# A change to a kernel

A Trainium2 kernel in raw Bass. Each change is traced through the code before it is run; then its result is given, and at the end why.

## The inputs

From the reference program:

~~~python
D_MODEL = 1024
BATCH = 1
SEQ = 2048
DEPTH = 1
DEC_BATCH = 8
DEC_SEQ = 1
PAST_LEN = 4096
PAGE_SIZE = 128
N_META = 16
D_MIX = D_MODEL
D_ATT = D_MIX // 2
D_RNN = D_MIX - D_ATT
HEAD_DIM = 64
N_ATT_HEADS = D_ATT // HEAD_DIM
N_RNN_BLOCKS = 8
RNN_BLOCK = D_RNN // N_RNN_BLOCKS
RNN_CONV = 4
RG_C = 8.0
D_FF = 11 * D_MODEL // 4
FFN_CONV = 3
Q_BLOCK = 128
EPS = 1e-6
ATT_SCALE = HEAD_DIM ** -0.5
FORGET_BIAS_LO = 2.0
FORGET_BIAS_HI = 6.0
D_IN = 3 * D_ATT + N_ATT_HEADS + 2 * D_RNN
SPLIT_IDX = (D_ATT, 2 * D_ATT, 3 * D_ATT, 3 * D_ATT + N_ATT_HEADS, 3 * D_ATT + N_ATT_HEADS + D_RNN)
kernel_name = 'fox_rglru_hymba_decode_step'
~~~

The reference program's inputs, by name, type and shape:

~~~text
x_prompt: float32 [1, 2048, 1024]
x_sample: float32 [8, 1, 1024]
cache_k: float32 [1, 320, 128, 8, 64]
cache_v: float32 [1, 320, 128, 8, 64]
cache_logf: float32 [1, 320, 128, 8]
state_rnn_h: float32 [1, 8, 512]
state_rnn_conv: float32 [1, 8, 3, 512]
state_ffn_conv: float32 [1, 8, 2, 2816]
page_table: int32 [8, 32]
meta_tokens: float32 [16, 1024]
norm_mix: float32 [1, 1024]
w_in: float32 [1, 1024, 2568]
b_forget: float32 [1, 8]
rnn_conv_w: float32 [1, 4, 512]
rnn_conv_b: float32 [1, 512]
w_rg_a: float32 [1, 8, 64, 64]
b_rg_a: float32 [1, 512]
w_rg_x: float32 [1, 8, 64, 64]
b_rg_x: float32 [1, 512]
rg_lambda: float32 [1, 512]
norm_att_out: float32 [1, 512]
norm_rnn_out: float32 [1, 512]
w_out: float32 [1, 1024, 1024]
norm_ffn: float32 [1, 1024]
w_ffn_up: float32 [1, 1024, 5632]
ffn_conv_w: float32 [1, 3, 2816]
ffn_conv_b: float32 [1, 2816]
w_ffn_down: float32 [1, 2816, 1024]
norm_final: float32 [1024]
~~~

## The kernel

This version passes the check below. Parts that the changes do not touch are left out, as marked.

~~~python
from contextlib import ExitStack
import numpy as np
import concourse.bass as bass
from concourse import mybir
F32 = mybir.dt.float32
F32R = mybir.dt.float32r
BF16 = mybir.dt.bfloat16
I32 = mybir.dt.int32
ALU = mybir.AluOpType
ACT = mybir.ActivationFunctionType
AX = mybir.AxisListType
P = 128
DM = 1024
KC = DM // P
DATT = 512
DRNN = 512
NH = 8
HD = 64
# ... lines 19 to 30 left out
TPR = NMETA + SEQ
NS = 8
TP = 2080
NB = 5
BW = TP // NB
# ... lines 36 to 38 left out
QW = HB // 2
LASTP = TPR - (NB - 1) * BW
PAGES = 32
DEN_W = 43
NPG = NS * PAGES
# ... lines 44 to 50 left out
BIG = -1e30
def inner_landed(f):
    return 16 * (f // NGR) + 16 + (32 * 4 * NS + 16 if f % NGR >= 3 else 0)
class Steps:
    def __init__(self, eng, sem):
        self.eng, self.sem, self.base, self.k = eng, sem, 0, 0
    def inc(self, ins):
        ins.then_inc(self.sem, 1)
        self.k += 1
    def settle(self):
        self.eng.wait_ge(self.sem, self.base + self.k)
# ... lines 62 to 68 left out
    return [(0, P), (P, P), (2 * P, P), (3 * P, BW - 3 * P)]
def rows_landed(n):
    return 32 * ((n - 10) // NRS + 1)
def cols(j, w=BW):
    return slice(j * w, (j + 1) * w)
# ... lines 74 to 79 stand in the diff
    for j in range(NB):
        end = min((j + 1) * BW, TPR)
        for kt in range((end + P - 1) // P):
            q0 = max(j * BW, kt * P)
# ... lines 84 to 97 left out
def attention_plan(first, last):
    plan = [[] for _ in TILES]
    for n, at in ((0, (0, 2, 3)), (1, (45, 47, 48))):
        if n == 0 and not first or n == 1 and last:
# ... lines 102 to 105 left out
    if not first:
        for t, step in ((1, "evict last"), (2, "row out"), (6, "invert"), (8, "turned"), (12, "spread"), (16, "times"),
                        (18, "times"), (19, "store")):
            plan[t].append((step, 0))
    if last:
# ... lines 111 to 119 left out
    for g in range(PAGES // 2):
        if first:
            if g >= len(EARLY):
# ... lines 123 to 126 left out
        else:
            if g % 2:
                plan[5 + (37 if last else 43) * g // 15].append(("pages", g // 2))
            if not last:
# ... lines 131 to 134 left out
    if not last:
# ... lines 136 to 142 left out
def load_order(first, last):
    found = []
    for b in range(PAGES // 4):
        at = 27 + 23 * (2 * b + 1) // 15 if first else 5 + (37 if last else 43) * (2 * b + 1) // 15
# ... lines 147 to 158 left out
def build(nc, a, out):
    ctx = ExitStack()
    with ctx:
        def sb(name, shape, dt, stack=ctx):
            return stack.enter_context(nc.sbuf_tensor(name, shape, dt))
# ... lines 164 to 178 left out
        rdenT = dram("rdenT", (NH, TP))
        identF = sb("identF", [P, P], F32)
        identB = sb("identB", [P, P], BF16)
        maskQ = sb("maskQ", [P, P], BF16)
# ... lines 183 to 188 stand in the diff
        rstate = sb("rstate", [P, 4, 3, NS], F32)
        rh0 = sb("rh0", [P, 4, 16], F32)
        bf = sb("bf", [P, 1], F32)
        fsel = sb("fsel", [P, NH], F32)
# ... lines 193 to 198 left out
        WR = sb("WR", [P, 2, KC, P], F32, m1)
# ... lines 200 to 209 left out
        ZS = sb("ZS", [P, NB, BW], F32, m1)
        TS = sb("TS", [P, 2, 4, P], F32, m1)
        RX = sb("RX", [P, TP + 3], F32, m1)
# ... lines 213 to 218 left out
        FD = sb("FD", [P, NT, 2 * NH], F32, m1f)
# ... lines 220 to 223 left out
        QA = sb("QA", [P, 2, TP], F32R, m2)
        QB = sb("QB", [P, 2, TP], F32R, m2)
        KA = sb("KA", [P, 2, TP], F32R, m2)
        KB = sb("KB", [P, 2, TP], F32R, m2)
        VA = sb("VA", [P, 2, NT, HD + 1], F32, m2)
        PT = sb("PT", [P, 3, BW], F32, m2)
        AO = sb("AO", [P, 2, TP], F32, m2)
# ... lines 231 to 233 left out
        NM = sb("NM", [P, NT, 66], F32, m2)
        Kpg = sb("Kpg", [P, 4, 2, DATT], F32, m2)
        Vpg = sb("Vpg", [P, 4, 2, DATT], F32, m2)
        prod = sb("prod", [P, 4, 2, DATT], F32, m2)
        cnew = sb("cnew", [P, NS, NH], F32, m2)
        scw = sb("scw", [P, 2, 1 + PAGES + 3, NH], F32, m2)
        sc = scw[:, :, 0:1 + PAGES, :]
# ... lines 241 to 248 left out
        pgid = sb("pgid", [1, NPG], I32, m2)
        pgcol = sb("pgcol", [P, 2], I32, m2)
        cb = sb("cb", [P, NS, 1 + PAGES, NH], F32, m2)
        gap = sb("gap", [P, KEEP], F32, m2)
        rden = sb("rden", [P, TP], F32, m2)
        Kst2 = sb("Kst2", [P, TP], F32, m2)
        qb = sb("qb", [P, 2, DATT], F32, m2)
        knb = sb("knb", [1, 2, DATT], F32, m2)
# ... lines 257 to 266 stand in the diff
        m3t = ExitStack()
        SQ = sb("SQ", [P, KC, TP], F32, m3t)
        MF = sb("MF", [P, KC, TP], F32, m3t)
        m3t.close()
# ... lines 271 to 280 left out
        NG = sb("NG", [P, 2, QW], F32, m3a)
# ... lines 282 to 298 left out
        YX = sb("YX", [P, 2, BW], F32, m4)
# ... lines 300 to 318 left out
        PS = ctx.enter_context(nc.psum_tensor("PS", [P, 8, 512], F32))
        c_ld = sem("c_ld")
        c_pool = sem("c_pool")
# ... lines 322 to 348 left out
        dv = sem("dv")
# ... lines 350 to 362 left out
        phase_end = sem("phase_end")
# ... lines 364 to 366 left out
        lf_ld = sem("lf_ld")
        lf_tp = sem("lf_tp")
        lf_ev = sem("lf_ev")
        lf_dv = sem("lf_dv")
        cb_ok = sem("cb_ok")
# ... lines 372 to 451 left out
        def _(e):
# ... lines 453 to 494 left out
            def page_ids(name, s, g):
                if g % 4 == 0:
                    at = pgid[0:1, bass.ds(s * PAGES + 2 * g, 8)]
# ... lines 498 to 508 left out
            def fetch_cached_values(s, g):
                e.wait_ge(vd, 16 * s + g + 1)
                e.sem_inc(go, 1)
                fetch_pages("cache_v", Vpg, vg_ld, s, g)
# ... lines 513 to 543 left out
            e.wait_ge(phase_end, 4)
# ... lines 545 to 547 left out
            e.dma_start(cnew[:].rearrange("p s h -> p (s h)"),
                        out["logf_sample"][0, :, 0].rearrange("s h -> (s h)").partition_broadcast(P)).then_inc(lf_ld, 16)
# ... lines 550 to 560 left out
                fetch_first_keys(g)
            e.wait_ge(prep, 7)
            e.wait_ge(dec, 2)
            fetch_head(1)
            for g in range(8, PAGES // 2):
# ... lines 566 to 572 stand in the diff
            for g in range(4):
                fetch_keys(1, g)
            sync_head(0, 0, load_order(True, False), 2)
            for ii in range(2):
                for v in range(2):
# ... lines 578 to 581 left out
            e.wait_ge(phase_end, 8)
# ... lines 583 to 678 left out
            for j in range(NB):
                def sync_pair(i, last=False, fills=((), (), (), ())):
                    n, oc = 16 * j + 4 * i, 2 * i
                    ahead = not (last and j == NB - 1)
                    for c in range(4):
                        if c < 2:
                            fetch_down(n + c + 2, oc + 1, c)
                        elif ahead:
                            fetch_down(n + c + 2, 0 if last else oc + 2, c - 2)
                        if c == 1:
                            fetch_x2(8 * j + oc + 1, oc + 1, j, 1)
                        if c == 3 and ahead:
                            fetch_x2(8 * j + oc + 2, 0 if last else oc + 2, j + 1 if last else j, 0)
# ... lines 692 to 714 left out
        def _(e):
            pool = Steps(e, c_pool)
            pool.inc(e.memset(identF[:], 0.0))
            pool.inc(e.memset(epsT[:], EPS))
            pool.settle()
            pool.inc(e.affine_select(out=identF[:], in_=identF[:], compare_op=ALU.not_equal, fill=1.0, base=0,
                                     pattern=[[-1, P]], channel_multiplier=1))
            for m in (identB, maskQ, maskK, onesF, triu, rh0, attS):
                pool.inc(e.memset(m[:], 1.0 if m in (onesF, triu) else 0.0))
            pool.settle()
            pool.inc(e.affine_select(out=identB[:], in_=identB[:], compare_op=ALU.not_equal, fill=1.0, base=0,
                                     pattern=[[-1, P]], channel_multiplier=1))
            pool.inc(e.affine_select(out=maskQ[:], in_=maskQ[:], compare_op=ALU.is_ge, fill=BIG, base=0,
                                     pattern=[[-1, P]], channel_multiplier=1))
            pool.inc(e.affine_select(out=maskK[:], in_=maskK[:], compare_op=ALU.is_ge, fill=BIG, base=0,
                                     pattern=[[1, P]], channel_multiplier=-1))
            pool.inc(e.affine_select(out=triu[:], in_=triu[:], compare_op=ALU.is_ge, fill=0.0, base=0,
                                     pattern=[[1, P]], channel_multiplier=-1))
            def split_w(n, use, u):
                e.wait_ge(w_ld[u], 16 * use + 16)
                if not (isinstance(n, int) and n < 2):
                    e.wait_ge(g_mm, 5 * n - 5)
                e.sem_inc(go, 1)
                e.tensor_copy(WH[:, u], WR[:, u]).then_inc(w_hi, 1)
                e.wait_ge(w_hi, n + 1)
# ... lines 740 to 745 stand in the diff
            e.wait_ge(x_lo, NT)
            e.wait_ge(x_ev, 2 * NT)
            e.wait_ge(x_st[0], 16 * 9 + 1)
            e.wait_ge(x_st[1], 16 * 8 + 1)
# ... lines 750 to 755 left out
            e.sem_inc(phase_end, 1)
# ... lines 757 to 764 left out
            def prepare(i, v, first=0, last=7):
                own = 7 * i
                if first == 0:
                    e.wait_ge(st_ld, 80 * i + 64)
                for n in range(first, last):
                    e.wait_ge(prep, own + n)
# ... lines 771 to 781 left out
                    elif n == 5:
                        e.tensor_tensor(QB[0:HD, v], Qst[0:HD], QB[0:HD, v].bitcast(F32), ALU.subtract).then_inc(prep, 1)
                    else:
                        e.tensor_tensor(KB[HD:P, v], Kst2[HD:P], KB[HD:P, v].bitcast(F32), ALU.subtract)\
                            .then_inc(prep, 1)
            def pool_products(s, v, first, last):
                for g in range(first, last):
# ... lines 789 to 800 left out
            e.wait_ge(phase_end, 4)
            e.memset(scw[:, :, 1 + PAGES:1 + PAGES + 3, :], 0.0).then_inc(c_att2, 1)
# ... lines 803 to 805 left out
            for g in range(2):
                e.indirect_dma_start(out=lpage[:, g], out_offset=None,
# ... lines 808 to 825 left out
                                pattern=[[1, DATT]], channel_multiplier=-HD).then_inc(c_att2, 1)
            e.wait_ge(c_att2, 10)
            for q in range(4):
                rows = headmask[q * 32:q * 32 + 32]
# ... lines 830 to 836 stand in the diff
            pool_products(2, 0, 0, 4)
            def pool_head(i, v, more=True):
                e.wait_ge(pv, 51 * i + 1)
                e.wait_ge(kpp, 16 * i + 20)
# ... lines 841 to 856 left out
            e.sem_inc(phase_end, 1)
            e.wait_ge(phase_end, 8)
# ... lines 859 to 865 left out
            def halve_v(m, u):
# ... lines 867 to 874 left out
                e.tensor_tensor(VL[:, u], VR[:, u], VH[:, u].bitcast(F32), ALU.subtract).then_inc(v_lo, 1)
# ... lines 876 to 878 left out
            def norm_low(n):
                c = cols(n, HB)
                e.wait_ge(nhi, n + 1)
                e.tensor_tensor(ML[:, 0:4, c], MF[:, 0:4, c], MH[:, 0:4, c].bitcast(F32), ALU.subtract)\
                    .then_inc(nlo, 1)
            def x2_low(n):
                c = cols(n - 10, HB)
                e.wait_ge(nhi, n + 1)
                e.tensor_tensor(ML[:, :, c], NR[:, n % NRS], MH[:, :, c].bitcast(F32), ALU.subtract).then_inc(nlo, 1)
            def square(k, j, s, first):
# ... lines 889 to 891 left out
                else:
# ... lines 893 to 895 left out
                    e.tensor_tensor(R2[:, cols(j)], R2[:, cols(j)], sqt[:], ALU.add).then_inc(x2_acc, 1)
            pool.inc(e.memset(pick[:], 0.0))
            pool.settle()
# ... lines 899 to 930 left out
            def low_down(n, h):
                e.wait_ge(d_hi, n + 1)
                e.tensor_tensor(DL[h][:], DR[:, h], DH[h][:].bitcast(F32), ALU.subtract).then_inc(d_lo, 1)
# ... lines 934 to 942 left out
        def _(e):
# ... lines 944 to 958 left out
            def empty(t, rows=P):
# ... lines 960 to 964 left out
                e.activation(XH[:, :, t * P:t * P + rows], nrm[:, :, 0:rows], ACT.Copy).then_inc(x_ev, 1)
                e.activation(xst[:, u, :, 0:rows], raw[:, :, 0:rows], ACT.Copy).then_inc(x_ev, 1)
# ... lines 967 to 969 left out
            e.wait_ge(c_pool, 3)
# ... lines 971 to 979 left out
            e.wait_ge(c_pool, 14)
# ... lines 981 to 984 left out
            def take_tail(ev, slot, stored):
                e.wait_ge(t_pe, ev + 2)
                e.wait_ge(t_st[slot], stored + 1)
                e.activation(TS[0:TAIL, slot, 0], PS[0:TAIL, 5, 0:P], ACT.Copy).then_inc(t_ev, 1)
# ... lines 989 to 1022 left out
            def take_rows(ev, slot, stored, j, kv, c):
                e.wait_ge(t_pe, ev + 2)
                e.wait_ge(t_st[slot], stored + 1)
                e.activation(TS[:, slot, 0:3], PS[:, 5, 0:3 * P].rearrange("p (m n) -> p m n", n=P), ACT.Copy)
                e.activation(TS[0:TAIL, slot, 3], PS[0:TAIL, 5, 3 * P:4 * P], ACT.Copy).then_inc(t_ev, 1)
# ... lines 1028 to 1036 left out
            def take_states(ev, slot, stored, c):
                e.wait_ge(t_pe, ev + 2)
                e.wait_ge(t_st[slot], stored + 1)
                e.activation(TS[0:TP - TPR + 1, slot, 0], PS[0:TP - TPR + 1, 5, 0:P], ACT.Copy).then_inc(t_ev, 1)
# ... lines 1041 to 1104 left out
            e.activation(KA[0:HD, 0], Kst2[0:HD], ACT.Copy).then_inc(prep, 1)
# ... lines 1106 to 1110 left out
            e.wait_ge(r_act, 22 * 4 + 1)
            e.wait_ge(t_ev, 53)
            e.sem_inc(phase_end, 1)
            e.wait_ge(phase_end, 4)
# ... lines 1115 to 1128 stand in the diff
                e.activation(sc[:, v], sc[:, v], ACT.Exp).then_inc(de, 1)
            def maxima_row(i, v, g):
                w = min(512, TP - 512 * g)
                e.wait_ge(nt, 5 * i + g + 1)
                e.activation(QA[HD:HD + 2, v, 512 * g:512 * g + w], PS[HD:HD + 2, 3 - g % 2, 0:w], ACT.Copy)\
# ... lines 1134 to 1136 left out
            def evict(i, u, j):
# ... lines 1138 to 1141 left out
                e.activation(AO[0:HD + 1, u, j * BW:j * BW + w], PS[0:HD + 1, 4 + (u + j) % 2, 0:w], ACT.Copy)\
                    .then_inc(on, 1)
            def row_out(i, u, blocks):
# ... lines 1145 to 1147 left out
                e.dma_start(RD[0:rows, 0, 0:w // rows], AO[HD:HD + 1, u, 0:w].rearrange("o (p n) -> o p n", p=rows))\
# ... lines 1149 to 1160 left out
            def store_out(i, u, blocks):
                e.wait_ge(rd, 3 * i + 3)
                w = min(blocks * BW, TPR)
                e.dma_start(mixT[bass.ds(i * HD, HD), 0:w], AO[0:HD, u, 0:w]).then_inc(ao_st[u], 16)
            def store_last():
                e.wait_ge(on, 5 * NH + 5)
                e.dma_start(mixT[(NH - 1) * HD:NH * HD, (NB - 1) * BW:TPR], AO[0:HD, 1, (NB - 1) * BW:TPR])\
                    .then_inc(ao_st[1], 16)
            def act_head(i, u, plan):
                for t, (j, kt, q0, n, kr) in enumerate(TILES):
# ... lines 1171 to 1174 left out
                    for what, n in plan[t - 1] if t else ():
# ... lines 1176 to 1182 left out
                        if what == "evict last":
# ... lines 1184 to 1203 left out
            e.sem_inc(phase_end, 1)
            e.wait_ge(phase_end, 8)
# ... lines 1206 to 1215 left out
            def norm_high(n):
                c = cols(n, HB)
                e.wait_ge(nst, n + 1)
                e.activation(MH[:, :, c], MF[:, :, c], ACT.Copy).then_inc(nhi, 1)
# ... lines 1220 to 1223 left out
            def x2_high(n):
                e.wait_ge(nr_ld[n % NRS], rows_landed(n))
                e.wait_ge(u_mm, 35 + (n - 10) // 2 + 1)
                e.activation(MH[:, :, cols(n - 10, HB)], NR[:, n % NRS], ACT.Copy).then_inc(nhi, 1)
# ... lines 1228 to 1259 left out
            def act_up(i, u):
# ... lines 1261 to 1264 left out
                for j in range(NB):
# ... lines 1266 to 1268 left out
                    if j == 1:
                        e.wait_ge(tt_pe, f + 2)
                        e.wait_ge(tt_st[u], 32 * i + 1)
                        e.activation(TT[:, u], PS[0:TAIL, 7, 0:P], ACT.Copy).then_inc(tt_ev, 1)
# ... lines 1273 to 1286 left out
            def split_down(n, h):
# ... lines 1288 to 1290 left out
                e.activation(DH[h][:], DR[:, h], ACT.Copy).then_inc(d_hi, 1)
            def inner_high(j, q):
# ... lines 1293 to 1296 left out
                e.activation(GH[:, f % RING], GR[f % NGR], ACT.Copy).then_inc(gg_hi, 1)
# ... lines 1298 to 1365 left out
        def _(e):
# ... lines 1367 to 1376 left out
            def low(t, rows=P):
# ... lines 1378 to 1381 left out
                e.tensor_tensor(XL[:, :, c], nrm[:, :, 0:rows], XH[:, :, c].bitcast(F32),
                                ALU.subtract).then_inc(x_lo, 1)
# ... lines 1384 to 1425 left out
            def decay_sums():
# ... lines 1427 to 1438 left out
                e.scalar_tensor_tensor(out=lo.bitcast(F32R), in0=FE[:], scalar=-8.0, in1=hi, op0=ALU.mult,
                                       op1=ALU.subtract).then_inc(f_dv, 1)
# ... lines 1441 to 1466 left out
            for j in range(NB):
                e.wait_ge(g_mm, j + 1)
                e.tensor_scalar(RX[:, 3 + j * BW:3 + (j + 1) * BW], PS[:, FORGET_BANKS[j], 0:BW], bf[:, 0:1], None, ALU.add)\
# ... lines 1470 to 1479 left out
            g_steps.settle()
            g_steps.inc(e.scalar_tensor_tensor(out=sp[:, :, 0], in0=sp[:, :, 4], scalar=4.0, in1=sp[:, :, 5],
                                               op0=ALU.mult, op1=ALU.add))
            g_steps.settle()
# ... lines 1484 to 1490 left out
            for i in range(2):
                for u in range(2):
# ... lines 1493 to 1499 left out
                    smp = slice(TPR, TPR + NS)
                    for j in range(NB):
# ... lines 1502 to 1507 left out
                        if j == 0:
                            e.wait_ge(r_ld, 16 * c + 16)
                            e.wait_ge(r_act, 22 * c + 1)
                            g_steps.inc(e.tensor_scalar(r[:], x[:, 0:TP], tap(0), tap(4), ALU.mult, ALU.add))
                            g_steps.settle()
                        elif j < 4:
                            g_steps.inc(e.scalar_tensor_tensor(out=r[:], in0=x[:, j:j + TP], scalar=tap(j), in1=r[:],
                                                               op0=ALU.mult, op1=ALU.add))
                            g_steps.settle()
                        else:
                            g_steps.inc(e.tensor_scalar(r[:, smp], rstate[:, one, 0, :].rearrange("p o s -> p (o s)"),
                                                        tap(0), tap(4), ALU.mult, ALU.add))
                            g_steps.settle()
                            for k in (1, 2):
                                g_steps.inc(e.scalar_tensor_tensor(
                                    out=r[:, smp], in0=rstate[:, one, k, :].rearrange("p o s -> p (o s)"),
                                    scalar=tap(k), in1=r[:, smp], op0=ALU.mult, op1=ALU.add))
                                g_steps.settle()
                            e.scalar_tensor_tensor(out=r[:, smp], in0=x[:, 3 + TPR:3 + TPR + NS], scalar=tap(3),
                                                   in1=r[:, smp], op0=ALU.mult, op1=ALU.add).then_inc(r_conv, 1)
                    def times_one_plus_a(j):
# ... lines 1529 to 1531 left out
                        g_steps.inc(e.scalar_tensor_tensor(out=xj, in0=al[:, cols(j)], scalar=1.0, in1=xj,
                                                           op0=ALU.add, op1=ALU.mult))
                    for j in range(NB):
# ... lines 1535 to 1540 left out
                        e.scalar_tensor_tensor(out=x[:, 3 + j * BW:3 + (j + 1) * BW], in0=RT[:, 0], scalar=1.0,
                                               in1=r[:, cols(j)], op0=ALU.add, op1=ALU.mult).then_inc(r_u, 1)
                        if j:
                            times_one_plus_a(j - 1)
                    for j in range(NB):
# ... lines 1546 to 1548 left out
                        if j == 0:
                            times_one_plus_a(NB - 1)
                            e.wait_ge(r_act, 22 * c + 22)
                            g_steps.settle()
                            g_steps.inc(e.tensor_tensor(x[:, 3:3 + TP], x[:, 3:3 + TP], w[:], ALU.mult))
                            g_steps.settle()
                        elif j == 1:
                            e.tensor_tensor_scan(w[:, 0:TPR], al[:, 0:TPR], x[:, 3:3 + TPR], 0.0, ALU.mult, ALU.add)
# ... lines 1557 to 1559 left out
                            e.tensor_tensor(w[:, TPR:TP], w[:, TPR:TP], x[:, 3 + TPR:3 + TP], ALU.add)\
# ... lines 1561 to 1567 left out
            e.sem_inc(phase_end, 1)
# ... lines 1569 to 1576 left out
            g_steps.settle()
# ... lines 1578 to 1582 left out
                    e.wait_ge(mx, 45 * i + 45)
                    e.tensor_reduce(MX[:], MP[:], AX.X, ALU.max).then_inc(nm, 1)
                    e.wait_ge(nm, 2 * i + 1)
                    e.tensor_scalar(NM[:, :, HD].bitcast(F32R), MX[:], -1.0, None, ALU.mult).then_inc(nm, 1)
            def page_scores(s, v, g):
# ... lines 1588 to 1625 stand in the diff
                e.wait_ge(kp, s + 1)
                e.tensor_reduce(scw[0:1, v, 0, :], p.rearrange("p (h d) -> p h d", d=HD), AX.X, ALU.add).then_inc(kf, 1)
                e.wait_ge(kf, 4 * s + 2)
                e.scalar_tensor_tensor(out=sc[:, v], in0=sc[:, v], scalar=0.125, in1=cb[:, s], op0=ALU.mult,
                                       op1=ALU.subtract).then_inc(kf, 1)
                e.wait_ge(kf, 4 * s + 3)
                e.tensor_reduce(mloc[:, v], sc[:, v].rearrange("p g h -> p h g"), AX.X, ALU.max).then_inc(kf, 1)
            def sample_top(s, bank):
# ... lines 1634 to 1636 left out
                e.tensor_scalar(mdiag[:], identF[0:NH, 0:NH], mtop[:, 0:1], None, ALU.mult).then_inc(kq, 1)
            def scores_less(s, v, bank):
                most = PS[:, bank, P:P + NH]
                e.wait_ge(mr, 2 * s + 3)
                e.tensor_tensor(sc[:, v], sc[:, v], most.unsqueeze(1).to_broadcast([P, 1 + PAGES, NH]),
                                ALU.subtract).then_inc(kf, 1)
            def sample_sums(s, v):
                e.wait_ge(de, s + 1)
                e.tensor_reduce(dsum[:, v], sc[:, v].rearrange("p g h -> p h g"), AX.X, ALU.add).then_inc(dn, 1)
# ... lines 1646 to 1648 left out
            def dve_head(i, u, plan):
# ... lines 1650 to 1652 left out
                def times(i, u, w, half):
                    e.wait_ge(rd_ld, 48 * i + 48)
                    part = slice(half * (w // 2), w if half else w // 2)
                    e.tensor_tensor(AO[0:HD, u, part], AO[0:HD, u, part], rden[0:HD, part], ALU.mult).then_inc(rd, 1)
# ... lines 1657 to 1660 left out
                for t in range(len(TILES)):
                    for what, n in plan[t]:
# ... lines 1663 to 1678 left out
                        if what == "top":
                            sample_top(i + n, 6 + (plan is PLANS[0] and n == 0))
                        if what == "less":
                            scores_less(i + n, v, 6 + (plan is PLANS[0] and n == 0))
# ... lines 1683 to 1707 left out
            at = slice((NB - 1) * BW, TPR)
            e.wait_ge(pv, 51 * NH + 1)
            e.reciprocal(AO[HD:HD + 1, 0, 0:LASTP], PS[HD:HD + 1, 4 + NB % 2, 0:LASTP]).then_inc(rd, 1)
            e.wait_ge(ao_st[1], 16 * 4 + 1)
            e.tensor_copy(AO[0:HD, 1, at], PS[0:HD, 4 + NB % 2, 0:LASTP]).then_inc(rd, 1)
            e.wait_ge(rd, 3 * NH + 2)
            e.wait_ge(pv, 51 * NH + 2)
            e.tensor_tensor(AO[0:HD, 1, at], AO[0:HD, 1, at], PS[0:HD, 6, 0:LASTP], ALU.mult).then_inc(on, 1)
# ... lines 1716 to 1720 left out
            e.sem_inc(phase_end, 1)
            e.wait_ge(phase_end, 8)
# ... lines 1723 to 1731 left out
            def norm_low(n):
                c = cols(n, HB)
                e.wait_ge(nhi, n + 1)
                e.tensor_tensor(ML[:, 4:8, c], MF[:, 4:8, c], MH[:, 4:8, c].bitcast(F32), ALU.subtract)\
                    .then_inc(nlo_dve, 1)
            def add_first_residual(k):
# ... lines 1738 to 1740 left out
                e.tensor_tensor(XS[:, s], XS[:, s], PS[:, s, 0:BW], ALU.add).then_inc(u_ev, 1)
            def add_residual(m, j):
                e.wait_ge(u_mm, 5 * m + j + 1)
                e.wait_ge(xs_ld[j], 16 * m + 16)
                e.tensor_tensor(XS[:, j], XS[:, j], PS[:, j, 0:BW], ALU.add).then_inc(u_ev, 1)
            def x2_low(n):
                c = cols(n - 10, HB)
                e.wait_ge(nhi, n + 1)
                e.tensor_tensor(ML[:, :, c], NR[:, n % NRS], MH[:, :, c].bitcast(F32), ALU.subtract).then_inc(nst, 1)
# ... lines 1750 to 1783 left out
            with e.Fori(0, FC // 2) as i:
                g_steps.start(i, 2 * (2 * NB + 3 + NB))
                for u in range(2):
# ... lines 1787 to 1792 left out
                    def convolve(j):
# ... lines 1794 to 1804 left out
                        ins = e.scalar_tensor_tensor(out=d, in0=x[:, o + 2:o + 2 + BW], scalar=tap(2), in1=d,
                                                     op0=ALU.mult, op1=ALU.add)
                        if j == NB - 1:
# ... lines 1808 to 1815 left out
                            ins = e.scalar_tensor_tensor(out=d, in0=x[:, 2 + TPR:2 + TPR + NS], scalar=tap(2), in1=d,
                                                         op0=ALU.mult, op1=ALU.add)
                        ins.then_inc(gcv, 1)
# ... lines 1819 to 1849 left out
            def add_x2(n, v):
                e.wait_ge(dk, 22 * n + 22)
                e.wait_ge(yx_ld[v], yx0 + 8 * (n - v) + 16)
                e.tensor_tensor(YX[:, v], YX[:, v], PS[:, v, 0:BW], ALU.add).then_inc(y_ev, 1)
            def final_apply(j):
                e.wait_ge(y_tk, 8 * j + 9)
                e.tensor_reduce(yr[:], yq[:], AX.X, ALU.add).then_inc(y_rc, 1)
# ... lines 1857 to 1886 left out
        def _(e):
            e.wait_ge(c_pool, 3)
            def turn(t, rows=P):
# ... lines 1890 to 1894 left out
                for src, b in ((hn[0:rows, t % NHN], 4 * u + 2), (xin[0:rows, t % NXI], 4 * u)):
                    for k in range(KC):
                        mm = e.transpose(PS[:, b + k // 4, (k % 4) * P:(k % 4) * P + rows],
                                         src[:, k * P:(k + 1) * P], identF[0:rows, 0:rows])
                mm.then_inc(x_tp, 1)
            for t in range(NT):
                turn(t, P if t < NT - 1 else TAIL)
            def project(n, u, j, hi, lo, w_hi_t, w_lo_t):
                e.wait_ge(g_ev, 5 * n + j + 1)
                for k in range(KC):
                    for q, (w, x) in enumerate(((w_hi_t, hi), (w_hi_t, lo), (w_lo_t, hi))):
                        mm = e.matmul(PS[:, j, 0:full(j)], w[:, u, k], x[:, k, j * BW:j * BW + full(j)],
                                      start=(k == 0 and q == 0), stop=(k == KC - 1 and q == 2))
                mm.then_inc(g_mm, 1)
# ... lines 1909 to 1914 left out
            def forget_block(j):
# ... lines 1916 to 1919 left out
                for a in range(2):
                    for x in (XH, XL):
                        for b in range(4):
                            k = 4 * a + b
                            mm = e.matmul(PS[32 * b:32 * b + 32, bank, 0:BW], WR[:, 0, k, 0:32], x[:, k, cols(j)].bitcast(F32),
                                          start=(a == 0 and x is XH), stop=(a == 1 and x is XL))
                mm.then_inc(g_mm, 1)
            def forget_step(j):
                if j == 0:
                    e.wait_ge(g_ev, 10)
                    for t in range(NT):
                        w = min(P, TP - t * P)
                        mm = e.matmul(PS[0:w, 5, t * NH:(t + 1) * NH], RX[:, 3 + t * P:3 + t * P + w], fsel[:],
                                      start=True, stop=True)
                    mm.then_inc(f_tp, 1)
                if j == 2:
                    e.wait_ge(f_dv, 2)
                    flat = FL[:].rearrange("p t h -> p (t h)")
                    e.wait_ge(c_pool, 14)
                    e.matmul(PS[:, 6, 0:NT * NH], triu[:], flat, start=True, stop=True)
                    e.matmul(PS[:, 7, 0:NT * NH], onesF[:], flat, start=True, stop=True).then_inc(f_tp, 1)
                if j == NB - 1:
                    e.wait_ge(f_dv, 3)
                    for g in range(NB):
                        if g >= 3:
                            e.wait_ge(f_ev, g - 2)
                        for t in range(4 * g, min(4 * g + 4, NT)):
                            w = min(P, TP - t * P)
                            mm = e.transpose(PS[0:16, 5 + g % 3, (t % 4) * P:(t % 4) * P + w], FD[0:w, t, :],
                                             identF[0:w, 0:w])
                        mm.then_inc(f_tp, 1)
            def tail(j, c):
                if j == 0:
# ... lines 1953 to 1956 left out
                    e.transpose(PS[0:TAIL, 5, 0:P], ZS[:, NB - 1, 3 * P:BW], identF[:]).then_inc(t_pe, 1)
# ... lines 1958 to 1965 left out
            for i in range(2):
                for u in range(2):
# ... lines 1968 to 1970 left out
                    def turn_rows(done, ev, j):
                        e.wait_ge(g_ev, done)
                        e.wait_ge(t_ev, ev + 1)
                        for m, (o, w) in enumerate(seg(j)):
                            mm = e.transpose(PS[0:w, 5, m * P:(m + 1) * P], ZS[:, j, o:o + w], identF[:])
                        mm.then_inc(t_pe, 1)
                    def after_k(j):
                        if j == 0:
                            e.wait_ge(g_ev, 5 * n + 10)
                            e.wait_ge(t_ev, ev + 1)
                            e.transpose(PS[0:TAIL, 5, 0:P], ZS[:, NB - 1, 3 * P:BW], identF[:]).then_inc(t_pe, 1)
# ... lines 1982 to 2000 left out
                    e.transpose(PS[0:TP - TPR + 1, 5, 0:P], RW[:, TPR - 1:TP], identF[:]).then_inc(t_pe, 1)
# ... lines 2002 to 2004 left out
            e.sem_inc(phase_end, 1)
            def max_piece(i, v, p, banks):
# ... lines 2007 to 2016 left out
                mm = e.matmul(o[:, 0:n], QA[0:HD + 4, v, qt * P:qt * P + rows], KA[0:HD + 4, v, k0:k0 + n],
                              start=True, stop=not diag)
                if diag:
                    d = min(P, n)
                    mm = e.matmul(o[:, n - d:n], identB[0:rows, 0:rows], maskQ[0:rows, 0:d], start=False, stop=True)
                mm.then_inc(mm_mx, 1)
            def maxima_rows(i, g):
# ... lines 2024 to 2028 left out
                for t in range(4 * g, min(4 * g + 4, NT)):
                    w = min(P, TP - t * P)
                    mm = e.transpose(PS[0:HD + 2, 3 - g % 2, (t % 4) * P:(t % 4) * P + w], NM[0:w, t, :],
                                     identF[0:w, 0:w])
# ... lines 2033 to 2063 stand in the diff
                    e.wait_ge(mx, 45 * s + 45)
                e.sem_inc(go, 1)
                e.transpose(PS[0:NH, bank, 0:P], mloc[:, v], identF[:]).then_inc(mr, 1)
            def spread_max(s, bank):
                e.wait_ge(kq, 2 * s + 2)
                e.sem_inc(go, 1)
                e.matmul(PS[:, bank, P:P + NH], onesF[0:NH, :], mdiag[:], start=True, stop=True).then_inc(mr, 1)
            def pe_head(i, u, plan):
                def scores(t):
# ... lines 2073 to 2078 left out
                    ks, qs = slice(kt * P, kt * P + kr), slice(q0, q0 + n)
                    e.matmul(o[:, 0:n], KA[0:HD + 4, u, ks], QA[0:HD + 4, u, qs], start=True, stop=False)
                    d = min(n, kt * P + P - q0)
                    mm = e.matmul(o[:, 0:n], KB[:, u, ks], QB[:, u, qs], start=False, stop=d <= 0)
                    if d > 0:
                        m = q0 - kt * P
                        mm = e.matmul(o[:, 0:d], identB[0:kr, 0:kr], maskK[0:kr, m:m + d], start=False, stop=True)
                    mm.then_inc(sT, 1)
# ... lines 2087 to 2096 left out
                def weight_sum():
# ... lines 2098 to 2100 left out
                    e.matmul(PS[:, 7, 0:1], dwide[:, u], onesF[:, 0:1], start=True, stop=True).then_inc(df, 1)
                def pages(g):
# ... lines 2103 to 2108 left out
                    ends = g == PAGES // 4 - 1
# ... lines 2110 to 2113 left out
                    for c in range(4):
                        page = 4 * g + c
                        mm = e.matmul(PS[32 * c:32 * c + 32, 7, :],
                                      scw[:, u, 1 + page:5 + page, :].rearrange("p a h -> p (a h)"),
                                      Vpg[:, (page // 2) % 4, page % 2], start=(g == 0), stop=ends)
                        if c % 2:
                            mm.then_inc(vd, 1)
                scores(0)
                for t in range(len(TILES)):
# ... lines 2123 to 2125 left out
                    for what, n in plan[t]:
                        if what == "columns":
                            sample_columns(i - 1 + n)
                        if what == "piece":
                            if n == 2 and plan is not PLANS[0]:
                                e.wait_ge(kf, 4 * i + 5)
                            max_piece(i + 1, 1 - u, n, (2, 3, 6))
                        if what == "turn":
                            turn_max(i + n, (u + n) % 2, 6 + (plan is PLANS[0] and n == 0))
                        if what == "spread max":
                            spread_max(i + n, 6 + (plan is PLANS[0] and n == 0))
# ... lines 2137 to 2142 left out
            def sample_columns(s):
                e.wait_ge(od_s, 2 * s + 3)
                for c in range(4):
                    mm = e.matmul(PS[:, 7, c:c + 1], od[:, c * P:(c + 1) * P], onesF[:, 0:1], start=True, stop=True)
                mm.then_inc(av, 1)
# ... lines 2148 to 2153 left out
            e.matmul(PS[0:HD, 6, 0:LASTP], onesF[HD:HD + 1, 0:HD], AO[HD:HD + 1, 0, 0:LASTP], start=True, stop=True)\
# ... lines 2155 to 2158 left out
            e.sem_inc(phase_end, 1)
            e.wait_ge(phase_end, 8)
            def norm_total(n):
# ... lines 2162 to 2164 left out
                for q in range(KC // 2):
                    for g in range(4):
                        o = n * HB + (g % 2) * QW
                        mm = e.matmul(PS[32 * g:32 * g + 32, 5, 0:QW], onesF[:, 0:32],
                                      SQ[:, KC // 2 * (g // 2) + q, o:o + QW], start=(q == 0), stop=(q == KC // 2 - 1))
                mm.then_inc(nmm, 1)
            def norm_spread(n):
# ... lines 2172 to 2174 left out
                for g in range(4):
                    mm = e.matmul(PS[:, 6 + n % 2, QW * g:QW * g + QW], pick[:, g], NG[:, n % 2], start=True, stop=True)
                mm.then_inc(nsp, 1)
            def x2_total(j):
                e.wait_ge(x2_acc, NT + 35 + j + 1)
                e.wait_ge(nrs, max(10 + j - 1, 10))
                e.matmul(PS[:, 5 + j % 2, 0:BW], onesF[:], R2[:, cols(j)], start=True, stop=True).then_inc(nmm, 1)
            def first_dense(k):
                u, j, s = k % 2, k // 2, k % NB
                e.wait_ge(u_ev, k + 1)
                for c in range(KC):
                    for q, (w, x) in enumerate(((VH, MH), (VH, ML), (VL, MH))):
                        mm = e.matmul(PS[:, s, 0:full(j)], w[:, u, c], x[:, c, j * BW:j * BW + full(j)], start=(c == 0 and q == 0),
                                      stop=(c == KC - 1 and q == 2))
                mm.then_inc(u_mm, 1)
            def dense(m, u, j):
                e.wait_ge(u_ev, 5 * m + j + 1)
                for k in range(KC):
                    for q, (w, x) in enumerate(((VH, MH), (VH, ML), (VL, MH))):
                        mm = e.matmul(PS[:, j, 0:full(j)], w[:, u, k], x[:, k, j * BW:j * BW + full(j)], start=(k == 0 and q == 0),
# ... lines 2195 to 2201 stand in the diff
            e.wait_ge(v_lo, 2)
            for j in range(NB):
                e.wait_ge(nlo, 2 * j + 2)
                e.wait_ge(nlo_dve, nlo0 + 2 * j + 2)
# ... lines 2206 to 2229 left out
            def values_chunk(f, u):
                e.wait_ge(v_lo, 2 * f + 10)
                for j in range(NB):
                    dense(9 + 2 * f, 1, j)
                    if j == 0:
# ... lines 2235 to 2237 left out
                        e.transpose(PS[0:TAIL, 7, 0:P], GP[u][:, 2 + TP - TAIL:2 + TP], identF[:]).then_inc(tt_pe, 1)
# ... lines 2239 to 2251 left out
            def turn_sum(n, v):
# ... lines 2253 to 2256 left out
                for m, (o, w) in enumerate(seg(0)):
                    mm = e.transpose(PS[0:w, 4 + v, m * P:(m + 1) * P], YX[:, v, o:o + w], identF[:])
                mm.then_inc(y_tp, 1)
# ... lines 2260 to 2340 left out
~~~

## The check

Each version is built for the chip and then run in the instruction-level simulator with its race detector on. The run must end, and the outputs must be finite and agree with the reference within bounds. A version can fail by a data race, a semaphore race, a deadlock, NaN or inf, wrong values, a read of memory that it has not written, or a refusal by the build. The simulator fills memory that was never written with NaN and refuses most reads of bytes that still belong to an earlier tile.

## Change 1, to the kernel above

~~~diff
--- before.py
+++ after.py
@@ -74,6 +74,7 @@
 def full(j):
     return min(BW, NREAL - j * BW)
 EARLY = (32, 36, 40, 43)
+CACHED = (20, 25, 29, 31, 36, 41)
 FORGET_BANKS = (5, 6, 7, 4, 3)
 def score_tiles():
     found = []
@@ -183,6 +184,7 @@
         maskK = sb("maskK", [P, P], BF16)
         onesF = sb("onesF", [P, P], F32)
         triu = sb("triu", [P, P], F32)
+        prior = sb("prior", [P, P], F32)
         epsT = sb("epsT", [P, 1], F32)
         gains = sb("gains", [P, 2 * KC], F32)
         rtab = sb("rtab", [P, 4, 8], F32)
@@ -257,10 +259,10 @@
         gap2 = sb("gap2", [P, TP - 4 * DATT], F32, m2)
         Qst = sb("Qst", [P, TP], F32, m2)
         vnew = sb("vnew", [1, 2, DATT], F32, m2)
-        ctot = Vpg[:, 2:4].rearrange("p a b n -> p (a b n)")
+        earlier = Vpg[:, 0].rearrange("p b n -> p (b n)")
+        earlT = Vpg[:, 1].rearrange("p b n -> p (b n)")
         cwith = cb[:, :, 1:1 + PAGES, :].rearrange("p s g h -> p h s g")
         lpage = AO[:, 1, 0:NPG * NH].rearrange("p (g n) -> p g n", g=2)
-        segm = Vpg[:, 0:2].rearrange("p a b n -> p (a b n)")
         xtp = VA[:, 1].rearrange("p t d -> p (t d)")
         m2.close()
         m3 = ExitStack()
@@ -566,7 +568,7 @@
                 fetch_first_keys(g)
                 if g == 8:
                     fetch_query(1, 1)
-            e.wait_ge(cb_ok, 1)
+            e.wait_ge(lf_tp, 16)
             e.wait_ge(c_att, 2)
             for g in range(4):
                 fetch_cached_values(0, g)
@@ -740,6 +742,11 @@
                 e.tensor_tensor(WL[:, u], WR[:, u], WH[:, u].bitcast(F32), ALU.subtract).then_inc(w_lo, 1)
             split_w(0, 0, 0)
             split_w(1, 0, 1)
+            pool.inc(e.memset(prior[:], 0.0))
+            pool.settle()
+            for q in range(4):
+                d = slice(q * PAGES, (q + 1) * PAGES)
+                pool.inc(e.tensor_tensor(prior[d, d], triu[d, d], identF[d, d], ALU.subtract))
             e.wait_ge(x_tp, NT - NXI)
             e.memset(xin[0:TAIL, 0], 0.0).then_inc(x_pad, 1)
             e.wait_ge(x_hn, NT)
@@ -830,7 +837,6 @@
                 e.affine_select(out=rows, in_=rows, compare_op=ALU.is_ge, fill=0.0, base=HD - 1,
                                 pattern=[[-1, DATT]], channel_multiplier=HD).then_inc(c_att2, 1)
             e.wait_ge(c_att2, 14)
-            e.wait_ge(cb_ok, 1)
             prepare(1, 1, 3, 7)
             e.wait_ge(prep, 14)
             pool_products(1, 1, 0, 16)
@@ -1115,14 +1121,18 @@
             e.sem_inc(ex, 4)
             for g in range(2):
                 for b in range(2):
-                    e.wait_ge(lf_tp, 4 * g + b + 1)
+                    e.wait_ge(lf_tp, 8 * g + b + 1)
                     e.activation(xtp[:, 512 * b:512 * b + 512], PS[:, b, :], ACT.Copy).then_inc(lf_ev, 1)
                 for b in range(2):
-                    e.wait_ge(lf_tp, 4 * g + b + 3)
-                    for m, view in ((0, cwith), (1, ctot.rearrange("p (h s g) -> p h s g", h=NH, g=PAGES))):
-                        ins = e.activation(view[:, 4 * b:4 * b + 4, 4 * g:4 * g + 4],
-                                           PS[:, 4 + 2 * b + m, :].rearrange("p (h s g) -> p h s g", h=4, g=PAGES), ACT.Copy)
-                    ins.then_inc(lf_ev, 1)
+                    e.wait_ge(lf_tp, 8 * g + b + 3)
+                    e.activation(earlier[:, 512 * b:512 * b + 512], PS[:, 4 + b, :], ACT.Copy).then_inc(lf_ev, 1)
+                for b in range(2):
+                    e.wait_ge(lf_tp, 8 * g + b + 5)
+                    e.activation(earlT[:, 512 * b:512 * b + 512], PS[:, 6 + b, :], ACT.Copy).then_inc(lf_ev, 1)
+                for b in range(2):
+                    e.wait_ge(lf_tp, 8 * g + b + 7)
+                    e.activation(cwith[:, 4 * b:4 * b + 4, 4 * g:4 * g + 4],
+                                 PS[:, 4 + b, :].rearrange("p (h s g) -> p h s g", h=4, g=PAGES), ACT.Copy).then_inc(lf_ev, 1)
             def sample_exp(s, v):
                 e.wait_ge(kf, 4 * s + 5)
                 e.sem_inc(go, 1)
@@ -1588,38 +1598,31 @@
                 e.wait_ge(kpp, 16 * s + g + 1)
                 e.tensor_reduce(sc[:, v, 1 + 2 * g:3 + 2 * g, :], prod[:, g % 4].rearrange("p b (h d) -> p b h d", d=HD), AX.X,
                                 ALU.add).then_inc(kd, 1)
+            def new_bias(g):
+                if g == 0:
+                    e.wait_ge(lf_ld, 16)
+                e.wait_ge(lf_tp, 8 * g + 8)
+                own = slice(4 * g, 4 * g + 4)
+                e.tensor_tensor(cb[0:1, own, 0, :], cnew[0:1, own], PS[0:1, 6, 0:4 * NH].rearrange("p (h s) -> p s h", s=4),
+                                ALU.add).then_inc(cb_ok, 1)
             for p in range(len(PIECES)):
                 piece_max(0, p, (2, 3))
+                if p == CACHED[0]:
+                    e.wait_ge(phase_end, 4)
+                    g_steps.inc(e.memset(cb[:, :, 0, :], -BIG))
+                    g_steps.settle()
                 if p in EARLY:
-                    if p == EARLY[0]:
-                        e.wait_ge(phase_end, 4)
                     page_scores(0, 0, EARLY.index(p))
-            g_steps.inc(e.memset(segm, 1.0))
-            g_steps.settle()
-            g_steps.inc(e.memset(segm.rearrange("p (s g) -> p s g", g=PAGES)[:, :, 0], 0.0))
-            g_steps.settle()
+                if p == CACHED[3]:
+                    new_bias(0)
             e.sem_inc(on, 5)
-            e.wait_ge(lf_ev, 8)
-            incl = AO[:, 1, 0:NPG * NH]
-            g_steps.inc(e.tensor_tensor_scan(incl, segm, ctot, 0.0, ALU.mult, ALU.add))
-            g_steps.settle()
-            e.wait_ge(lf_ld, 16)
-            last = incl[0:1].rearrange("p (h s g) -> p s h g", h=NH, g=PAGES)[:, :, :, PAGES - 1]
-            g_steps.inc(e.memset(cb[:, :, 0, :], -BIG))
-            g_steps.settle()
-            g_steps.inc(e.tensor_tensor(cb[0:1, :, 0, :], cnew[0:1], last, ALU.add))
-            g_steps.settle()
-            g_steps.inc(e.tensor_tensor(incl, incl, ctot, ALU.subtract))
-            g_steps.settle()
-            for h in range(NH):
-                ins = e.tensor_tensor(cwith[:, h], incl.rearrange("p (h s g) -> p h s g", h=NH, g=PAGES)[:, h], cwith[:, h],
-                                      ALU.add)
-            ins.then_inc(cb_ok, 1)
+            new_bias(1)
             e.memset(VA[:, 1, :, HD:HD + 1], 1.0).then_inc(c_att, 1)
-            e.wait_ge(cb_ok, 1)
             def scores_end(s, v):
                 e.wait_ge(kd, 16 * s + 16)
                 if s == 0:
+                    e.wait_ge(cb_ok, 2)
+                    e.wait_ge(lf_ev, 16)
                     e.wait_ge(c_att2, 6)
                 p = prod[0:1, 0, 0]
                 e.tensor_tensor(p, knb[:, v], qb[0:1, v], ALU.mult).then_inc(kp, 1)
@@ -2033,31 +2036,44 @@
                 mm.then_inc(nt, 1)
             def cached_rows(g):
                 by_head = lpage[:, g].rearrange("p (s h) -> p h s", h=NH)
-                if g:
-                    e.wait_ge(lf_ev, 4)
                 for b in range(2):
                     for h in range(4):
                         mm = e.transpose(PS[:, b, h * P:(h + 1) * P], by_head[:, 4 * b + h], identF[:])
                     mm.then_inc(lf_tp, 1)
+                if g:
+                    e.wait_ge(lf_ev, 8)
+                for b in range(2):
+                    e.matmul(PS[:, 4 + b, :], prior[:], lpage[:, g, 512 * b:512 * b + 512], start=True, stop=True)\
+                        .then_inc(lf_tp, 1)
+            def earlier_rows(g):
+                e.wait_ge(lf_ev, 8 * g + 4)
+                if g:
+                    e.wait_ge(cb_ok, 1)
+                by_head = earlier.rearrange("p (s h) -> p h s", h=NH)
+                for b in range(2):
+                    for h in range(4):
+                        mm = e.transpose(PS[:, 6 + b, h * P:(h + 1) * P], by_head[:, 4 * b + h], identF[:])
+                    mm.then_inc(lf_tp, 1)
             def cached_sums(g):
-                e.wait_ge(lf_ev, 4 * g + 2)
+                e.wait_ge(lf_ev, 8 * g + 6)
+                for x in (xtp, earlT):
+                    e.matmul(PS[:, 6, 0:4 * NH], onesF[:], x[:, PAGES - 1:8 * P:PAGES], start=x is xtp, stop=x is earlT)
                 for b in range(2):
-                    e.matmul(PS[:, 4 + 2 * b, :], triu[:], xtp[:, 512 * b:512 * b + 512], start=True, stop=True)
-                    e.matmul(PS[:, 5 + 2 * b, :], onesF[:], xtp[:, 512 * b:512 * b + 512], start=True, stop=True)\
-                        .then_inc(lf_tp, 1)
+                    part = slice(512 * b, 512 * b + 512)
+                    e.matmul(PS[:, 4 + b, :], triu[:], xtp[:, part], start=True, stop=False)
+                    e.matmul(PS[:, 4 + b, :], onesF[:], earlT[:, part], start=False, stop=True).then_inc(lf_tp, 1)
             e.wait_ge(g_ev, 5 * NIN + 5)
             for p in range(len(PIECES)):
                 max_piece(0, 0, p, (2, 3))
-                if p == 20:
+                if p == CACHED[0]:
                     e.wait_ge(phase_end, 4)
                     e.wait_ge(lf_pg, 32)
-                if p in (20, 32):
-                    cached_rows(p // 32)
-                if p in (26, 38):
-                    cached_sums(p // 38)
+                    e.wait_ge(c_pool, 19)
+                if p in CACHED:
+                    (cached_rows, earlier_rows, cached_sums)[CACHED.index(p) % 3](CACHED.index(p) // 3)
             for g in range(NB):
                 maxima_rows(0, g)
-            e.wait_ge(lf_ev, 8)
+            e.wait_ge(lf_ev, 16)
             def turn_max(s, v, bank):
                 e.wait_ge(kf, 4 * s + 4)
                 if bank == 6:
@@ -2195,7 +2211,7 @@
                                       stop=(k == KC - 1 and q == 2))
                 mm.then_inc(u_mm, 1)
             norm_total(0)
-            e.wait_ge(c_pool, 16)
+            e.wait_ge(c_pool, 21)
             for n in range(3):
                 norm_total(n + 1)
                 norm_spread(n)
~~~

### Trace

1. The hunks in order.
   - `CACHED` lists six piece indices.
   - `prior` is a new [128,128] fp32 buffer, 512 bytes per partition.
   - `ctot` and `segm` go. `earlier` (Vpg slot 0) and `earlT` (Vpg slot 1) arrive.
   - The value fetch waits `lf_tp` 16 instead of `cb_ok` 1.
   - Pool builds `prior`, adding 5 to `c_pool`.
   - Pool drops its `cb_ok` wait before `prepare(1, 1, 3, 7)`.
   - ACT copies banks 0/1, 4/5, 6/7, then 4/5 again, per half.
   - DVE loses the scan and gains `new_bias`, with an earlier `phase_end` wait. `scores_end` gains waits.
   - PE gets `cached_rows`, `earlier_rows` and `cached_sums` at 20/25/29 and 31/36/41.
   - The later `c_pool` wait moves from 16 to 21.

2. `c_pool` count. Two memsets and one select give 3, seven memsets give 10, and four selects give 14. The `prior` memset gives 15 and four subtracts give 19. `pick` then gives 20, and the old 16 becomes 21. PE's `c_pool` 19 therefore covers all four blocks of `prior`. The `settle` after the memset waits for 15, which also covers the `triu` select. `identF` was settled earlier. Can an older `c_pool` 14 wait be met by the memset's increment? The Trainium skill states that the GpSimd queue is FIFO, but that its cores are not a barrier to one another. Completion is counted once all eight cores are done, and no read of `triu` is satisfied by fewer than 14 increments from that one queue in order. It closes.

3. Meaning of `prior`. In block q, `triu - identF` is 1 where k < m, and zero elsewhere. `matmul(prior, lpage)` gives, for page m, the sum over earlier pages of the same sample at each (position, head). Transposed, column h·128 + s·32 + g holds those position by position. `onesF` times that is the total of all earlier pages, and `triu` times `xtp` is the inclusive sum within the page. Their sum equals the old `incl - ctot + cwith`. For the new token, columns 31:1024:32 number 32 = 8 heads × 4 samples, so the view `(h s) -> s h` with s=4 fits `cnew[0:1, own]` of [1,4,8]. The values agree.

4. `lf_tp` and `lf_ev` for g=0. Transposes make `lf_tp` 1 and 2, and prior matmuls 3 and 4. ACT copies at 1, 2, 3, 4 give `lf_ev` 1..4. `earlier_rows` waits 4 and makes 5 and 6. ACT copies `earlT`, giving 5 and 6. `cached_sums` waits 6 and makes 7 and 8. ACT writes `cwith`, giving 7 and 8. For g=1 the same runs 9..16, with waits 12, 14 and end 16. Every constant matches.

5. Could a bank be written while read? Banks 4/5: prior matmuls for g=1 wait `lf_ev` 8, after the g=0 `cwith` reads. `cached_sums` into 4/5 follows `lf_ev` 6, past the `earlier` reads at 4. Banks 0/1 in g=1 follow `lf_ev` 6. Bank 6: sums follow `lf_ev` 6, when ACT has left 6 and 7. DVE then reads bank 6 in `new_bias(0)`, and `earlier_rows(1)` waits `cb_ok` 1 before its transposes. `max_piece` stays on banks 2 and 3 here. No pair meets within the sequence.

6. What about bank 6 after `new_bias(1)`? PE's end wait is `lf_ev` 16, which does not cover that DVE read. PE first runs `maxima_rows(0, g)`, which transposes `NM`. DVE writes `NM` with `nm` increments, and the printed DVE stretch from the piece loop through `new_bias(1)` contains no such call, so it comes afterwards on the same queue. The wait inside `maxima_rows` is left out. The skill says the VectorE queue is strict FIFO, and the transposes need `NM`. On the printed lines the read precedes any later bank 6 write such as pieces on `(2, 3, 6)`.

7. Buffers reused across halves. ACT overwrites `xtp` at `lf_tp` 9, raised by PE after `cached_sums(0)`. The skill says matmuls complete in program order, so the reads are over. `earlier` is rewritten at 11, `earlT` at 13, both past their g=0 readers. At the end, the value DMAs into Vpg wait `lf_tp` 16, the last PE read of `earlT`. ACT's own writes precede it through `lf_ev` 14. DVE's memset of VA's ones column follows `lf_tp` 16 through `new_bias(1)`, so `xtp` is no longer needed.

8. Deadlock. PE at 20 waits `phase_end` 4, as before, and DVE now waits there too. DVE gave its increment before the loop, as did PE. DVE's `new_bias(0)` follows `piece_max` 31, and PE issued `cached_sums(0)` at piece 29, which needs only ACT. At 31 PE waits `lf_ev` 8, which needs `lf_tp` 8, already issued. At 36 PE waits `cb_ok` 1, which needs `lf_tp` 8 and the `lf_ld` load issued after `phase_end` 4. At 41 it waits `lf_ev` 14. `new_bias(1)` needs 16 with no return dependence. ACT is now held until piece 41 rather than 38, with `page_scores` at 40 in between. That needs Pool products of sample 0. The lines producing them are left out, but printed Pool code places `prepare` for head 1 and sample 1 later. No cycle appears.

9. `cb` contents. DVE memsets plane 0 to 1e30 at piece 20, after `phase_end` 4 releases the m1 memory, and settles. `new_bias` fills partition 0 for samples 0..3, then 4..7. ACT's `cwith` writes planes 1..32, disjoint bytes from plane 0. `scores_end` at s=0 waits `cb_ok` 2 and `lf_ev` 16 before reading `cb`. Later samples follow on the same queue.

10. Dropped Pool wait. `prepare(1, 1, ...)` shows writes to QB and KB, and `pool_products` feeds `prod`. Neither name aliases `cb`, AO[:,1], VA[:,1] or Vpg in the printed aliases. Lines 771 to 781 are left out, so nothing printed there needs the wait.

11. Legality. `new_bias` has one PSUM input and one SBUF input, which VectorE allows. Pool works only on SBUF, on aligned 32-partition blocks. Matmul outputs are at most 512 fp32, one bank. Accumulation groups in banks 6 and 4+b open with `start` and never interleave in one bank. The strided moving operand is within 1105 columns of `xtp` and 1024 of `earlT`. The 512-byte growth is small, and the space total cannot be formed.

12. Forecast. The riskiest new access is DVE's read of bank 6 in `new_bias`, closed by `e.wait_ge(cb_ok, 1)` for the first half and by queue order ahead of the `nm` increments for the second. Remaining doubt sits in the omitted lines of `maxima_rows` and `prepare`, and in space. The version is expected to pass.

Verdict before the run: it passes the check (chance of passing: 83 in 100).

### Result

The version passed the check. It also gave the right result on a Trainium2 chip.

## Why change 1 passed

A near version failed with a data race:

~~~text
RaceCondition: Single-core race (core 0)
WRITE(cb) without proper synchronization with prior op WRITE(cb) which is DVE instruction #340, but this WRITE is only synchronized with DVE instructions through #338.
Prior Instruction I-14894 : DVE TensorTensor wait:S[lf_tp]>=8 out=[dt.float32@cb_set:[[2112, 1], [264, 4], [1, 8]]] in=[dt.float32@cnew_set:[[64, 1], [1, 32]], dt.float32@PS_set+3072:[[4096, 1], [1, 4], [4, 8]]] op=AluOpType.add  update:S[cb_ok]++1
Current Instruction I-14898 : DVE Memset wait:S[phase_end]>=4 out=[dt.float32@cb_set:[[2112, 128], [264, 8], [1, 8]]] mode=Const constant=1900671690  update:S[dv]++1
~~~

From that version to this one:

~~~diff
--- before.py
+++ after.py
@@ -1608,19 +1608,18 @@
             for p in range(len(PIECES)):
                 piece_max(0, p, (2, 3))
+                if p == CACHED[0]:
+                    e.wait_ge(phase_end, 4)
+                    g_steps.inc(e.memset(cb[:, :, 0, :], -BIG))
+                    g_steps.settle()
                 if p in EARLY:
-                    if p == EARLY[0]:
-                        e.wait_ge(phase_end, 4)
-                        g_steps.inc(e.memset(cb[:, :, 0, :], -BIG))
-                        g_steps.settle()
                     page_scores(0, 0, EARLY.index(p))
                 if p == CACHED[3]:
                     new_bias(0)
             e.sem_inc(on, 5)
-            e.wait_ge(lf_tp, 16)
+            new_bias(1)
             e.memset(VA[:, 1, :, HD:HD + 1], 1.0).then_inc(c_att, 1)
             def scores_end(s, v):
                 e.wait_ge(kd, 16 * s + 16)
                 if s == 0:
-                    new_bias(1)
                     e.wait_ge(cb_ok, 2)
                     e.wait_ge(lf_ev, 16)
~~~

The most breakable place is plane 0 of `cb`, which DVE writes twice: the fill `e.memset(cb[:, :, 0, :], -BIG)` on all 128 partitions, then `new_bias` on partition 0. The fill must come first and finish before the bias.

Here the fill stands under `if p == CACHED[0]:` (piece 20), followed by `g_steps.settle()`. `new_bias(0)` runs at `CACHED[3]` (piece 31) and `new_bias(1)` after the loop.

In the near version the fill stood under `if p == EARLY[0]:` (piece 32), one trip after `new_bias(0)`. The message names that pair: I-14894, the TensorTensor on `cb` that increments `cb_ok`, is DVE #340. Memset I-14898 is synchronized only through #338. The settle came after the fill, and nothing before the fill made it wait for the add. Even in order, the fill would have replaced the bias of samples 0 to 3 with 1e30 (not run).

The rule is the Trainium skill's VectorE page: queue order and the DRAIN do not by themselves make a same-engine read-after-write safe. The page measures only read-after-write; the message applies the same to two writes. The diff also moves `new_bias(1)` out of `scores_end`; the message does not show whether that move was needed.

The trace in hindsight. The forecast was right. Step 9 decided it: fill at piece 20, settle, then the two biases.

Step 6 is unsupported, and likely false, in "contains no such call, so it comes afterwards". The printed `nm` increments sit in a helper above `def page_scores`, after `e.wait_ge(mx, 45 * i + 45)`. That is likely `piece_max`, whose calls for head 0 all precede `new_bias(1)`. Step 12 repeats this in "ahead of the `nm` increments". `maxima_rows` writes `3 - g % 2`, banks 2 and 3, so it cannot hit bank 6. What orders later bank 6 writers in head 0's plan lies partly in left-out lines, so the last sentence of step 6 is not shown either.

The other counts hold: `c_pool` 19 and 21, `lf_tp` 16, `lf_ev` 16. Steps 8 and 10 rested on left-out lines. The result settles the doubts over those, bank 6 and space for these runs.

To carry over. When a fill and a partial overwrite of one buffer are placed on different trips of a loop, compare the trip numbers and find the completion wait between the two writes, even on one VectorE queue.
